# A change to a kernel

A Trainium2 kernel in Tile for eight cores. Each change is traced through the code before it is run; then its result is given, and at the end why.

## The inputs

From the reference program:

~~~python
D_MODEL = 1024
BATCH = 1
SEQ = 512
DEPTH = 1
GRID_W = 64
N_MEM = 256
EPS = 1e-6
ATT_HEADS = 8
ATT_KV_HEADS = 2
ATT_HEAD_DIM = 64
ATT_WIDTH = ATT_HEADS * ATT_HEAD_DIM
KV_WIDTH = ATT_KV_HEADS * ATT_HEAD_DIM
ROPE_THETA = 10000.0
Q_BLOCK = 128
SGU_GROUPS = 4
SGU_WIDTH = 512
SGU_GROUP_CH = SGU_WIDTH // SGU_GROUPS
SGU_CHUNK = 128
IN_COLS = ATT_WIDTH + 2 * KV_WIDTH + 2 * SGU_WIDTH + 2 * D_MODEL
X_HEADS = 4
X_HEAD_DIM = 128
X_WIDTH = X_HEADS * X_HEAD_DIM
N_GROUPS = 4
EXPERTS_PER_GROUP = 4
N_EXPERTS = N_GROUPS * EXPERTS_PER_GROUP
TOP_K = 2
D_EXPERT = 512
kernel_name = "hybrid_gated_gqa_gmlp_hmoe_encoder"
_drawn_inputs = setup_float32
def setup_float32(seed: int = 0) -> dict:
    key = jax.random.key(0)
    ks = iter(jax.random.split(key, 40))
    L = DEPTH
    f32 = jnp.float32
    def nrm(shape, scale):
        return jax.random.normal(next(ks), shape, f32) * scale
    def gain(shape):
        return 1.0 + 0.1 * jax.random.normal(next(ks), shape, f32)
    return {
        'x': nrm((BATCH, SEQ, D_MODEL), 1.0),
        'mem': nrm((BATCH, N_MEM, D_MODEL), 1.0),
        'g_mix': gain((L, D_MODEL)),
        'w_in': nrm((L, D_MODEL, IN_COLS), D_MODEL ** -0.5),
        'g_q': gain((L, ATT_HEAD_DIM)),
        'g_k': gain((L, ATT_HEAD_DIM)),
        'w_att_out': nrm((L, ATT_WIDTH, D_MODEL), ATT_WIDTH ** -0.5),
        'sgu_ln_g': gain((L, SGU_WIDTH)),
        'sgu_ln_b': nrm((L, SGU_WIDTH), 0.02),
        'w_s': nrm((L, SGU_GROUPS, SGU_CHUNK, SGU_CHUNK), 0.5 * SGU_CHUNK ** -0.5),
        'b_s': 1.0 + nrm((L, SGU_GROUPS, SGU_CHUNK), 0.1),
        'w_sgu_out': nrm((L, SGU_WIDTH, D_MODEL), SGU_WIDTH ** -0.5),
        'w_out': nrm((L, D_MODEL, D_MODEL), D_MODEL ** -0.5),
        'g_cross': gain((L, D_MODEL)),
        'g_mem': gain((L, D_MODEL)),
        'w_cq': nrm((L, D_MODEL, X_WIDTH), D_MODEL ** -0.5),
        'w_ckv': nrm((L, D_MODEL, 2 * X_WIDTH), D_MODEL ** -0.5),
        'w_co': nrm((L, X_WIDTH, D_MODEL), X_WIDTH ** -0.5),
        'g_moe': gain((L, D_MODEL)),
        'w_rg': nrm((L, D_MODEL, N_GROUPS), D_MODEL ** -0.5),
        'b_rg': nrm((L, N_GROUPS), 0.01),
        'w_re': nrm((L, D_MODEL, N_EXPERTS), D_MODEL ** -0.5),
        'b_re': nrm((L, N_EXPERTS), 0.01),
        'w_gate': nrm((L, N_EXPERTS, D_MODEL, D_EXPERT), D_MODEL ** -0.5),
        'w_up': nrm((L, N_EXPERTS, D_MODEL, D_EXPERT), D_MODEL ** -0.5),
        'w_down': nrm((L, N_EXPERTS, D_EXPERT, D_MODEL), D_EXPERT ** -0.5),
        'g_final': gain((D_MODEL,)),
    }
def setup_float32(seed=0):
    import zlib
    import numpy as np
    out = dict(_drawn_inputs(seed))
    spreads = {}
    factors = {'g_q': 7.466,
     'g_k': 7.169,
     'sgu_ln_b': 6.183,
     'g_cross': 4.043,
     'b_rg': 20.104,
     'b_re': 12.583}
    for name, (base, spread) in spreads.items():
        noise = np.random.default_rng([zlib.crc32(name.encode()), seed]).standard_normal(out[name].shape)
        drawn = base * np.exp(spread * noise) if base else spread * noise
        out[name] = __import__('jax').numpy.asarray(drawn.astype(out[name].dtype))
    for name, factor in factors.items():
        out[name] = (out[name] * factor).astype(out[name].dtype)
    return out
def setup_inputs():
    return {k: jnp.asarray(v).astype(jnp.bfloat16) for k, v in setup_float32(0).items()}
~~~

## The kernel

This version passes the check below. Parts that the changes do not touch are left out, as marked.

~~~python
import contextlib
import numpy as np
import concourse.bass as bass
from concourse import mybir
AF = mybir.ActivationFunctionType
OP = mybir.AluOpType
AX = mybir.AxisListType
BF = mybir.dt.bfloat16
F32 = mybir.dt.float32
FR = mybir.dt.float32r
G8 = [list(range(8))]
C8 = ("core_a", "core_b", "hbm")
EPS = 1e-6
CAP = 128
def input_shard_spec():
    return {
        "w_ckv": (None, None, C8),
        "sgu_ln_g": (None, C8),
        "sgu_ln_b": (None, C8),
        "w_s": (None, ("core_a", "core_b"), None, None),
        "b_s": (None, ("core_a", "core_b"), None),
        "w_gate": (None, C8, None, None),
        "w_up": (None, C8, None, None),
        "w_down": (None, C8, None, None),
    }
def _rope_tables():
    pos = np.arange(512)
    row = (pos // 64).astype(np.float32)
    col = (pos % 64).astype(np.float32)
    inv = (10000.0 ** (-np.arange(16, dtype=np.float32) / 16)).astype(np.float32)
    ang = np.concatenate([row[:, None] * inv, col[:, None] * inv], axis=1)
    t = np.stack([np.cos(ang) * 8.0, np.sin(ang) * 8.0], axis=1).astype(np.float32)
    return np.ascontiguousarray(t.reshape(4, 128, 2, 32).transpose(1, 0, 2, 3))
def kernel(tc, ins, outs):
    nc = tc.nc
    V, A, P, T, SP = nc.vector, nc.scalar, nc.gpsimd, nc.tensor, nc.sync
    with contextlib.ExitStack() as es:
        sb = es.enter_context(tc.sbuf_pool(name="sb", bufs=1))
        dbl = es.enter_context(tc.sbuf_pool(name="dbl", bufs=2))
        pp = es.enter_context(tc.psum_pool(name="pp", bufs=5))
        pr = es.enter_context(tc.psum_pool(name="pr", bufs=1))
        E_ = mybir.EngineType
# ... lines 43 to 45 left out
        def load(out, src, after=None, depth=3):
            d = SP.dma_start(out=out, in_=src)
            if len(flow) >= depth:
                tc.add_manual_dep(d.ins, flow[-depth].ins.name, sync_dep, reason="paced loads")
            if after is not None:
                tc.add_manual_dep(d.ins, after.ins.name, sync_dep, reason="exchange goes first")
            flow.append(d)
            return d
        nosync = mybir.DependencyInfo(mybir.DependencyClass.NoSync, mybir.DependencyReason.DATA)
        last_pool = []
        def po(inst):
            if last_pool:
                tc.add_manual_dep(inst.ins, last_pool[-1].ins.name, nosync, reason="GpSimd order")
            last_pool.append(inst)
            return inst
        def warm(n):
            for _ in range(n):
                mm(wbank[:], ident[:], wz[:], True, True)
        def S(name, shape, dt=BF, tag=None):
            return sb.tile(list(shape), dt, name=name, tag=tag or name)
        def D(name, shape, dt=F32, tag=None):
            return dbl.tile(list(shape), dt, name=name, tag=tag or name.rstrip("0123456789"))
        def PS(name, shape, dt=F32):
            return pp.tile(list(shape), dt, name=name, tag="ps")
        def coll(dst, src, st, **kw):
            with tc.collective(replica_groups=G8, shared_outs=[dst], sems=1, stream=st) as cc:
                (recv,) = cc.sems
                n = cc.remote_dma_broadcast_einops(dst, src, remote_sem=recv, **kw)
                po(cc.last_trigger)
                cc.wait_inc(recv, n, acquire=[dst])
        def mm(out, l, r, start, stop):
            T.matmul(out, l, r, start=start, stop=stop, skip_group_check=True)
        def rsq(ap, p, n):
            po(P.tensor_tensor(ap, ap, nhalf[0:p, 0:n], OP.pow))
        def ptr3(ap, n):
            return ap.unsqueeze(2).to_broadcast([128, ap.shape[1], n])
        wbank = pr.tile([128, 512], F32, name="wbank", tag="wbank")
        ident = S("ident", [128, 128])
        P.memset(ident[:], 1.0)
        P.affine_select(out=ident[:], in_=ident[:], compare_op=OP.is_equal, fill=0.0, base=0, pattern=[[-1, 128]], channel_multiplier=1)
        gm8 = S("gm8", [8, 128])
        A.dma_start(out=gm8[:], in_=ins["g_mix"][0].rearrange("(k p) -> k p", p=128))
        x = ins["x"][0]
        xt = [S(f"xt{i}", [128, 1024]) for i in range(4)]
        for i in range(4):
            SP.dma_start(out=xt[i][:], in_=x[i * 128:(i + 1) * 128, :])
        pid = SP.partition_id()
        wv = ins["w_in"][0].rearrange("(k p) c -> p k c", p=128)
        wA = S("wA", [128, 5, 8, 64])
        offs = [pid * 64, pid // 4 * 64 + 512, pid * 64 + 1280, pid // 4 * 64 + 640, pid * 64 + 768]
        for n in range(5):
            SP.dma_start(out=wA[:, n], in_=wv[:, :, bass.ds(offs[n], 64)])
        wG = S("wG", [128, 8, 256])
        SP.dma_start(out=wG[:], in_=wv[:, :, bass.ds(pid * 256 + 1792, 256)])
        rope_d = nc.inline_tensor(_rope_tables(), name="rope_tab")
        rope = S("rope", [128, 4, 2, 32], F32)
        gqk = S("gqk", [128, 2, 64])
        A.dma_start(out=gqk[:, 0], in_=ins["g_q"][0:1, :].partition_broadcast(128))
        A.dma_start(out=gqk[:, 1], in_=ins["g_k"][0:1, :].partition_broadcast(128))
        A.dma_start(out=rope[:], in_=rope_d[:])
        nhalf = S("nhalf", [128, 8], F32)
# ... lines 107 to 113 left out
        wsr = S("wsr", [128, 128])
        SP.dma_start(out=wsr[:], in_=ins["w_s"][0, 0])
        bsc = S("bsc", [128, 1])
        SP.dma_start(out=bsc[:], in_=ins["b_s"][0].rearrange("o p -> p o"))
        gsw = S("gsw", [128, 2, 64])
        gv2 = gqk[:].rearrange("p a (j t) -> p a j t", t=2)
        gs2 = gsw[:].rearrange("p a (j t) -> p a j t", t=2)
        po(P.tensor_scalar(gs2[:, :, :, 0], gv2[:, :, :, 1], -1.0, None, OP.mult))
        po(P.tensor_copy(gs2[:, :, :, 1], gv2[:, :, :, 0]))
        TA = S("TA", [128, 4, 2, 64], F32)
        TB = S("TB", [128, 4, 2, 64], F32)
        for a in range(2):
            for n, (tab, gg) in enumerate(((TA, gqk), (TB, gsw))):
                for t in range(2):
                    po(P.tensor_tensor(tab[:, :, a].rearrange("p i (j t) -> p i j t", t=2)[:, :, :, t], rope[:, :, n],
                                       gg[:, a].rearrange("p (j t) -> p j t", t=2)[:, :, t].unsqueeze(1).to_broadcast([128, 4, 32]), OP.mult))
        gv = S("gv", [32, 128])
        for n, nm in enumerate(["g_cross", "g_moe", "g_mem"]):
            SP.dma_start(out=gv[n * 8:n * 8 + 8, :], in_=ins[nm][0].rearrange("(k p) -> k p", p=128))
        SP.dma_start(out=gv[24:32, :], in_=ins["g_final"].rearrange("(k p) -> k p", p=128))
        mt = [S(f"mt{i}", [128, 1024]) for i in range(2)]
        for i in range(2):
            load(mt[i][:], ins["mem"][0, i * 128:(i + 1) * 128, :])
        wckv = S("wckv", [128, 8, 128])
        load(wckv[:], ins["w_ckv"][0].rearrange("(k p) c -> p k c", p=128))
        wAS = S("wAS", [128, 8, 1024])
        for h in range(4):
            for nm, p0 in (("w_att_out", 0), ("w_sgu_out", 64)):
                load(wAS[p0:p0 + 64, 2 * h:2 * h + 2], ins[nm][0, 128 * h:128 * h + 128].rearrange("(k p) c -> p k c", p=64))
        xown = S("xown", [64, 1024])
        SP.dma_start(out=xown[:], in_=x[bass.ds(pid * 64, 64), :])
        wOut = S("wOut", [128, 8, 1024])
        def load_out(h, after=None):
            load(wOut[:, h:h + 1], ins["w_out"][0, 128 * h:128 * h + 128].rearrange("(k p) c -> p k c", p=128), after=after)
        for h in range(6):
            load_out(h)
        idr = S("idr", [128, 128], FR)
        V.tensor_copy(idr[:], ident[:])
        wz = S("wz", [128, 512])
        V.memset(wz[:], 0.0)
        onr = S("onr", [128, 128], FR)
        V.tensor_scalar(onr[:], ident[:], 0.0, 1.0, OP.mult, OP.add)
        ones = S("ones", [128, 128])
        V.memset(ones[:], 1.0)
        gps = PS("gps", [128, 8], BF)
        T.transpose(gps[:], gm8[:], ident[:8, :8])
        gmx = S("gmx", [128, 8], F32)
        V.tensor_copy(gmx[:], gps[:])
        xT = S("xT", [128, 8, 512], FR)
        ss = S("ss", [128, 4], F32)
        def sumsq(eng, i):
            jk = D(f"jk{i}", [128, 1024], BF, tag="jk")
            if eng is A:
                A.activation(jk[:], xt[i][:], AF.Square, accum_out=ss[:, i:i + 1])
            else:
                V.scalar_tensor_tensor(jk[:], xt[i][:], 1.0, xt[i][:], OP.mult, OP.mult, accum_out=ss[:, i:i + 1])
        wB = S("wB", [128, 8, 5, 64], FR)
        def conv(eng, n):
            return (eng.copy if eng is A else eng.tensor_copy)(wB[:, :, n], wA[:, n])
        for i in range(4):
            ps = PS(f"tx{i}", [128, 8, 128], BF)
            for k in range(8):
                T.transpose(ps[:, k], xt[i][:, k * 128:(k + 1) * 128], ident[:])
            V.tensor_tensor(xT[:, :, i * 128:(i + 1) * 128], ps[:], ptr3(gmx[:], 128), OP.mult)
        sumsq(A, 0)
        conv(A, 0)
        sumsq(A, 1)
        conv(A, 1)
        sumsq(A, 2)
        conv(A, 4)
        sumsq(A, 3)
        po(conv(P, 2))
        po(conv(P, 3))
        warm(5)
        mx_ = S("mx_", [128, 4], F32)
        V.tensor_scalar(mx_[:], ss[:], 1.0 / 1024, EPS, OP.mult, OP.add)
        e64 = S("e64", [128, 4], F32)
        V.tensor_scalar(e64[:], mx_[:], 64 * EPS, None, OP.mult)
        rsm = S("rsm", [128, 4], F32)
        po(P.tensor_tensor(rsm[:], mx_[:], nhalf[:, 0:4], OP.pow))
        wH = S("wH", [128, 8, 256], FR)
        rsh = S("rsh", [128, 4], F32)
        po(P.tensor_scalar(rsh[:], rsm[:], 0.5, None, OP.mult))
        po(P.tensor_copy(wH[:, 0:4], wG[:, 0:4]))
        gsv = S("gsv", [128, 4, 64], F32)
        gu = S("gu", [128, 4, 64])
        vb = S("vb", [128, 4, 64])
        st = S("st", [128, 4, 2], F32)
        ssq = S("ssq", [128, 4, 2], F32)
        qk = S("qk", [128, 4, 2, 64], FR)
        t1s = []
        def normed(i, a):
            V.tensor_tensor(qk[:, i, a], t1s[i][:, a], ssq[:, i, a:a + 1].to_broadcast([128, 64]), OP.mult)
        for i in range(4):
# ... lines 208 to 210 left out
            t1 = dbl.tile([128, 2, 64], F32, name=f"t1{i}", tag="t1", bufs=4)
# ... lines 212 to 218 left out
            for a in (1, 0):
                jq = D(f"js{i}{a}", [128, 64], BF, tag="jq")
                A.activation(jq[:], z[:, a * 64:a * 64 + 64], AF.Square, accum_out=ssq[:, i, a:a + 1])
            A.activation(gsv[:, i], z[:, 128:192], AF.Gelu_apprx_tanh, scale=rsm[:, i:i + 1], accum_out=st[:, i, 0:1])
            A.activation(gu[:, i], z[:, 256:320], AF.Gelu_apprx_tanh, scale=rsm[:, i:i + 1])
            A.activation(vb[:, i], z[:, 192:256], AF.Copy, scale=rsm[:, i:i + 1])
            V.tensor_tensor(t1[:], t1[:], t2[:], OP.add)
            t1s.append(t1)
            if i % 2 == 1:
                V.tensor_tensor(ssq[:, i - 1:i + 1], ssq[:, i - 1:i + 1], e64[:, i - 1:i + 1].unsqueeze(2).to_broadcast([128, 2, 2]), OP.add)
                rsq(ssq[:, i - 1:i + 1].rearrange("p a b -> p (a b)"), 128, 4)
                if i == 1:
                    po(P.tensor_copy(wH[:, 4:8], wG[:, 4:8]))
            if i == 2:
                for a in (1, 0):
                    normed(0, a)
                    normed(1, a)
        A.activation(dum[:], nhalf[:], AF.Exp)
        for i in range(4):
            jv = D(f"jv{i}", [128, 64], tag="jv")
            V.scalar_tensor_tensor(jv[:], gsv[:, i], 1.0, gsv[:, i], OP.mult, OP.mult, accum_out=st[:, i, 1:2])
        stR = S("stR", [128, 8, 8], F32)
        coll(stR[:], st[:].rearrange("p i a -> p (i a)"), "st", repeat="R p f -> S p R f")
        wsT = S("wsT", [128, 128])
        gps2 = PS("gps2", [128, 32], BF)
        gT = S("gT", [128, 32], F32)
        qT = S("qT", [64, 512], FR)
        kT = S("kT", [64, 512], FR)
        tq = pr.tile([128, 512], FR, name="tq", tag="res0")
        tk = pr.tile([128, 512], FR, name="tk", tag="res1")
        def turned(b, a, dst, ps, cp):
            sl = slice(b * 256, b * 256 + 256)
            for i in (2 * b, 2 * b + 1):
                T.transpose(ps[0:64, i * 128:(i + 1) * 128], qk[:, i, a], idr[:])
            cp(dst[:, sl], ps[0:64, sl])
        gth = [S(f"gth{b}", [128, 2, 256]) for b in range(2)]
        def gate_mm(i, z):
            for k in range(8):
                mm(z, xT[:, k, i * 128:(i + 1) * 128], wH[:, k], k == 0, k == 7)
        def gate_act(i, z):
            A.activation(gth[i // 2][:, i % 2], z, AF.Tanh, scale=rsh[:, i:i + 1])
        zg0 = PS("zg0", [128, 2, 256])
        gate_mm(0, zg0[:, 0])
        turned(0, 1, kT, tk, A.copy)
        turned(0, 0, qT, tq, V.tensor_copy)
        gate_mm(1, zg0[:, 1])
        gate_act(0, zg0[:, 0])
        gate_act(1, zg0[:, 1])
        T.transpose(gps2[:], gv[:], ident[:32, :32])
        V.tensor_copy(gT[:], gps2[:])
        def gcol(n):
            return gT[:, n * 8:(n + 1) * 8]
        wckg = S("wckg", [128, 8, 128])
        po(P.tensor_tensor(wckg[:], wckv[:], ptr3(gcol(2), 128), OP.mult))
        zg1 = PS("zg1", [128, 256])
        gate_mm(2, zg1[:])
        gate_act(2, zg1[:])
        for a in (1, 0):
            normed(2, a)
            normed(3, a)
        turned(1, 1, kT, tk, A.copy)
        turned(1, 0, qT, tq, V.tensor_copy)
        snd1 = S("snd1", [128, 8, 2, 64])
        snd2 = S("snd2", [128, 8, 64])
        PT = S("PT", [128, 4, 512])
        osg = S("osg", [128, 4, 128])
        oP = pr.tile([128, 4, 64], F32, name="oP", tag="res0")
        ssx, pes, sms, nms = [], [], [], []
        for i in range(4):
            s = PS(f"s{i}", [128, 512])
            mm(s[:], qT[:, i * 128:(i + 1) * 128], kT[:], True, True)
            ssx.append(s)
        zg2 = pr.tile([128, 256], F32, name="zg2", tag="res1")
        gate_mm(3, zg2[:])
        def att_m(i):
            nm = D(f"nm{i}", [128, 1], tag="nm")
            V.tensor_reduce(nm[:], ssx[i][:], AX.X, OP.max)
            V.tensor_scalar(nm[:], nm[:], -0.125, None, OP.mult)
            pe = D(f"pe{i}", [128, 512], BF, tag="pe")
            sm = dbl.tile([128, 1], F32, name=f"sm{i}", tag="sm", bufs=4)
            A.activation(pe[:], ssx[i][:], AF.Exp, bias=nm[:], scale=0.125, accum_out=sm[:])
            pes.append(pe)
            sms.append(sm)
        def att_n(i):
            tp = PS(f"pt{i}", [128, 4, 128], BF)
            for j in range(4):
                T.transpose(tp[:, j], pes[i][:, j * 128:(j + 1) * 128], ident[:])
            A.copy(PT[:, :, i * 128:(i + 1) * 128], tp[:])
        def att_v(i):
            for j in range(4):
                mm(oP[:, i], PT[:, j, i * 128:(i + 1) * 128], vb[:, j], j == 0, j == 3)
        def att_o(i):
            V.reciprocal(sms[i][:], sms[i][:])
            V.tensor_scalar(osg[:, i, 0:64], oP[:, i], sms[i][:], None, OP.mult)
        s4 = S("s4", [128, 8], F32)
        mu2 = S("mu2", [128, 4], F32)
        var = S("var", [128, 4], F32)
        vn0 = S("vn0", [128, 4, 64], F32)
        vn = S("vn", [128, 4, 64])
        sts = s4[:].rearrange("p (i a) -> p i a", a=2)
        att_m(0)
        att_m(1)
        gate_act(3, zg2[:])
        att_n(0)
        V.tensor_reduce(s4[:], stR[:].rearrange("p r f -> p f r"), AX.X, OP.add)
        V.tensor_scalar(s4[:], s4[:], 1.0 / 512, None, OP.mult)
        V.tensor_tensor(mu2[:], sts[:, :, 0], sts[:, :, 0], OP.mult)
        V.tensor_tensor(var[:], sts[:, :, 1], mu2[:], OP.subtract)
        V.tensor_scalar(var[:], var[:], 0.0, EPS, OP.max, OP.add)
        rsq(var[:], 128, 4)
        po(P.tensor_tensor(vn0[:], gsv[:], sts[:, :, 0:1].to_broadcast([128, 4, 64]), OP.subtract))
        po(P.tensor_tensor(vn0[:], vn0[:], lng[:].unsqueeze(1).to_broadcast([128, 4, 64]), OP.mult))
        att_m(2)
        att_v(0)
        att_n(1)
        att_m(3)
        att_v(1)
        att_n(2)
        wps = pr.tile([128, 128], BF, name="wps", tag="res1")
        T.transpose(wps[:], wsr[:], ident[:])
        V.tensor_copy(wsT[:], wps[:])
        att_v(2)
        att_n(3)
        for i in range(4):
            V.scalar_tensor_tensor(vn[:, i], vn0[:, i], var[:, i:i + 1], lnb[:], OP.mult, OP.add)
        att_v(3)
        vm = pr.tile([128, 256], F32, name="vm", tag="res1")
        mm(vm[:], wsT[:], vn[:].rearrange("p a c -> p (a c)"), True, True)
        bsf = S("bsf", [128, 1], F32)
        V.tensor_copy(bsf[:], bsc[:])
        for i in range(4):
            att_o(i)
        V.scalar_tensor_tensor(osg[:, :, 64:128], vm[:].rearrange("p (a c) -> p a c", c=64), bsf[:], gu[:], OP.add, OP.mult)
        sT = PS("sT", [128, 512], BF)
        for i in range(4):
            T.transpose(sT[:, i * 128:(i + 1) * 128], osg[:, i], ident[:])
        o_ready = V.tensor_copy(snd2[:].rearrange("p s t -> p (s t)"), sT[:])
        rcv2 = S("rcv2", [128, 8, 64])
        coll(rcv2[:], snd2[:], "o", rearrange="R p S t -> S p R t")
        for a in range(2):
            ps = PS(f"gt{a}", [128, 512], BF)
            for i in range(4):
                T.transpose(ps[:, i * 128:(i + 1) * 128], gth[i // 2][:, i % 2, a * 128:(a + 1) * 128], ident[:])
            V.tensor_scalar(snd1[:, :, a], ps[:].rearrange("p (s t) -> p s t", t=64), 0.5, 0.5, OP.mult, OP.add)
        rcv1 = S("rcv1", [128, 8, 2, 64])
        coll(rcv1[:], snd1[:], "g", rearrange="R p S a t -> S p R a t")
        for h in range(6, 8):
            load_out(h)
        wCq = S("wCq", [128, 8, 512])
        wCo = S("wCo", [128, 4, 1024])
        for h in range(2):
            load(wCq[:, 4 * h:4 * h + 4], ins["w_cq"][0, 512 * h:512 * h + 512].rearrange("(k p) c -> p k c", p=128), after=o_ready if h == 0 else None)
        for h in range(2):
            load(wCo[:, 2 * h:2 * h + 2], ins["w_co"][0, 256 * h:256 * h + 256].rearrange("(k p) c -> p k c", p=128))
        selt = np.zeros((8, 1, 32), np.float32)
        for c in range(8):
            selt[c, 0, 2 * c] = 1.0
            selt[c, 0, 16 + 2 * c + 1] = 1.0
        sel_d = nc.inline_tensor(selt, name="sel_tab")
        sel = S("sel", [128, 2, 16], F32)
        SP.dma_start(out=sel[:].rearrange("p a b -> p (a b)"),
                     in_=sel_d[bass.ds(pid, 1)].rearrange("o p f -> (o p) f").partition_broadcast(128))
        brt = S("brt", [64, 20])
        SP.dma_start(out=brt[:, 0:4], in_=ins["b_rg"][0:1, :].partition_broadcast(64))
# ... lines 383 to 387 left out
        wu = S("wu", [128, 2, 8, 512], tag="xT")
        def load_exp(w, nm, e, after=None):
            n = w.shape[2] // 4
            for h in range(4):
                load(w[:, e, h * n:h * n + n], ins[nm][0, e, h * n * 128:(h + 1) * n * 128].rearrange("(k p) f -> p k f", p=128), after=after)
                after = None
# ... lines 394 to 396 left out
        P.memset(utri[:], 1.0)
        P.affine_select(out=utri[:], in_=utri[:], compare_op=OP.is_gt, fill=0.0, base=0, pattern=[[1, 128]], channel_multiplier=-1)
        onem = S("onem", [128, 1])
        P.memset(onem[:], 1.0 / 1024)
        iot = S("iot", [128, 128])
        P.iota(iot[:], pattern=[[1, 128]], base=1, channel_multiplier=0, allow_small_or_imprecise_dtypes=True)
        mss = S("mss", [128, 2], F32)
        jm = [D(f"mjk{i}", [128, 1024], BF, tag="jk") for i in range(2)]
        mT = S("mT", [128, 8, 256], tag="wA")
        res = [pr.tile([128, 4, 64], F32, name=f"res{b}", tag=f"res{b}") for b in range(2)]
        for ct in range(8):
            mm(res[ct // 4][:, ct % 4], xown[:, ct * 128:(ct + 1) * 128], ident[:64, :64], ct % 4 == 0, False)
        for i in range(2):
            ps = PS(f"mtp{i}", [128, 8, 128], BF)
            for k in range(8):
                T.transpose(ps[:, k], mt[i][:, k * 128:(k + 1) * 128], ident[:])
            (A.copy if i == 0 else V.tensor_copy)(mT[:, :, i * 128:(i + 1) * 128], ps[:])
        for i in range(2):
            A.activation(jm[i][:], mt[i][:], AF.Square, accum_out=mss[:, i:i + 1])
        warm(2)
        m1 = S("m1", [128, 8, 64], F32, tag="TB")
        m2 = S("m2", [128, 8, 64], F32, tag="xt1")
        mg = S("mg", [128, 8, 64])
# ... lines 420 to 422 left out
        for h in range(2):
            ya = PS(f"ya{h}", [128, 4, 64])
            yb = PS(f"yb{h}", [128, 4, 64])
            for k in range(8):
                for c4 in range(4):
                    ct = 4 * h + c4
                    mm(ya[:, c4], wAS[0:64, k, ct * 128:(ct + 1) * 128], rcv2[0:64, k], k == 0 and c4 == 0, k == 7)
                    mm(yb[:, c4], wAS[64:128, k, ct * 128:(ct + 1) * 128], rcv2[64:128, k], k == 0 and c4 == 0, k == 7)
            hs_ = slice(4 * h, 4 * h + 4)
            V.tensor_tensor(m1[:, hs_], ya[:], gts[:, 4 * h:4 * h + 4], OP.mult)
            V.tensor_tensor(m2[:, hs_], yb[:], gts[:, 8 + 4 * h:12 + 4 * h], OP.mult)
            V.tensor_tensor(mg[:, hs_], m1[:, hs_], m2[:, hs_], OP.add)
        V.tensor_scalar(mss[:], mss[:], 1.0 / 1024, EPS, OP.mult, OP.add)
        rsq(mss[:], 128, 2)
        mdg = S("mdg", [128, 2, 128], FR)
        for i in range(2):
            A.activation(mdg[:, i], ident[:], AF.Copy, scale=mss[:, i:i + 1])
        mrp = PS("mrp", [128, 256])
        kvp = PS("kvp", [128, 256])
        for k in range(8):
            mm(kvp[:], wckg[:, k], mT[:, k], k == 0, k == 7)
        for i in range(2):
            mm(mrp[:, i * 128:(i + 1) * 128], onr[:], mdg[:, i], True, True)
        mrs = S("mrs", [128, 256], F32)
        A.copy(mrs[:], mrp[:])
        V.tensor_tensor(kvs[:], kvp[:], mrs[:], OP.mult)
        coll(kv[:], kvs[:], "kv", repeat="R p f -> S p R f")
        for k in range(4):
            for ct in range(8):
                mm(res[ct // 4][:, ct % 4], wOut[:, k, ct * 128:(ct + 1) * 128], mg[:, k], False, False)
        for b in range(2):
            for k in range(4, 8):
                for c4 in range(4):
                    ct = 4 * b + c4
                    mm(res[b][:, c4], wOut[:, k, ct * 128:(ct + 1) * 128], mg[:, k], False, k == 7)
        def split(g, dg_, dq):
            def xg_(b):
                V.tensor_tensor(dg_[:, 4 * b:4 * b + 4], res[b][:], g[:, 4 * b:4 * b + 4].unsqueeze(2).to_broadcast([128, 4, 64]), OP.mult)
            def xq_(b):
                A.activation(dq[:, 4 * b:4 * b + 4], res[b][:], AF.Square)
            xg_(0)
            xg_(1)
            xq_(0)
            xq_(1)
# ... lines 467 to 543 left out
        hall = S("hall", [128, 4, 1024], tag="wAS")
# ... lines 545 to 571 left out
        V.tensor_scalar(c0[:], mef, m8[:, 0:1], None, OP.is_equal)
        V.tensor_scalar(den[:], e1[:], 1.0, gsum[:], OP.add, OP.mult)
        w0 = S("w0", [64, 1], F32)
        V.reciprocal(w0[:], den[:])
        V.tensor_scalar(c1[:], mef, m8[:, 1:2], e1[:], OP.is_equal, OP.mult)
        V.tensor_tensor(c0[:], c0[:], c1[:], OP.add)
        c_ready = V.tensor_scalar(cs[:, 0:16], c0[:], w0[:], None, OP.mult)
        cw = S("cw", [128, 4, 18], F32)
        coll(cw[:], cs[:], "c", repeat="R (q j) f -> S (R q) j f", sizes=dict(j=4))
        A.activation(dum[:], nhalf[:], AF.Silu)
        wd = S("wd", [128, 2, 4, 1024], tag="wOut")
        warm(13)
        load_exp(wg, "w_gate", 1, after=c_ready)
        load_exp(wu, "w_up", 1)
        load_exp(wd, "w_down", 0)
        load_exp(wd, "w_down", 1)
        wt = S("wt", [128, 4, 2, 16], F32)
        wo = S("wo", [128, 4, 2], F32)
        for e in range(2):
            V.tensor_tensor(wt[:, :, e], cw[:, :, 0:16], sel[:, e].unsqueeze(1).to_broadcast([128, 4, 16]), OP.mult)
        V.tensor_reduce(wo[:], wt[:], AX.X, OP.add)
        msk = S("msk", [128, 4, 2])
        V.tensor_scalar(msk[:], wo[:], 0.0, None, OP.is_gt)
        pos = PS("pos", [128, 4, 2])
        mm(pos[:].rearrange("p j e -> p (j e)"), utri[:], msk[:].rearrange("p j e -> p (j e)"), True, False)
        for j in range(3):
            n = 3 - j
            mm(pos[:, j + 1:4], ones[:], msk[:, j:j + 1].to_broadcast([128, n, 2]), False, j == 2)
        psel = S("psel", [128, 4, 2], F32)
        V.scalar_tensor_tensor(psel[:], pos[:], 1.0, msk[:], OP.add, OP.mult)
        wm = S("wm", [128, 4, 2])
        P.tensor_tensor(wm[:], wo[:], cw[:, :, 17:18].to_broadcast([128, 4, 2]), OP.mult)
        Pr = S("Pr", [128, 4, 2, CAP], tag="rope")
        for j in (2, 3, 0, 1):
            for e in range(2):
                (P if j == 2 and e == 0 or j == 3 and e == 1 else V).tensor_scalar(Pr[:, j, e], iot[:, 0:CAP], psel[:, j, e:e + 1], cw[:, j, 16:17], OP.is_equal, OP.mult)
        xe = S("xe", [128, 8, 2, CAP])
        for d2 in range(4):
            ps = PS(f"ga{d2}", [128, 2, 2 * CAP])
            for dd in range(2):
                dt = 2 * d2 + dd
                for j in (0, 1, 2, 3):
                    mm(ps[:, dd], hall[:, j, dt * 128:(dt + 1) * 128], Pr[:, j].rearrange("p e c -> p (e c)"), j == 0, j == 3)
            dst = xe[:, 2 * d2:2 * d2 + 2].rearrange("p a e c -> p a (e c)")
            if d2 % 2 == 0:
                V.tensor_copy(dst, ps[:])
            else:
                A.copy(dst, ps[:])
        ye = S("ye", [128, 2, 1024], tag="PT")
        PwT = S("PwT", [128, 2, 512], tag="snd1")
        gus = []
        sw = S("sw", [128, 2], F32)
        wps_ = PS("swp", [128, 2])
        for e in range(2):
            tp = PS(f"pw{e}", [128, 4, 128], BF)
            for j in range(4):
                T.transpose(tp[:, j], Pr[:, j, e], ident[:])
            V.tensor_copy(PwT[:, e], tp[:].rearrange("p a b -> p (a b)"))
            for j in range(4):
                mm(wps_[:, e:e + 1], Pr[:, j, e], wm[:, j, e:e + 1], j == 0, j == 3)
# ... lines 632 to 698 left out
~~~

## The check

Each version is built for the chip and then run in the instruction-level simulator with its race detector on. The run must end, and the outputs must be finite and agree with the reference within bounds. A version can fail by a data race, a semaphore race, a deadlock, NaN or inf, wrong values, a read of memory that it has not written, or a refusal by the build. The simulator fills memory that was never written with NaN and refuses most reads of bytes that still belong to an earlier tile. Tile gives a tile its slot at its first write; tiles of one tag take their slots in the order in which the code first writes them, while other ready work may be reordered; a deadlock over slots is found when the kernel is built.

## Change 1, to the kernel above

~~~diff
--- before.py
+++ after.py
@@ -90,6 +90,7 @@
         for i in range(4):
             SP.dma_start(out=xt[i][:], in_=x[i * 128:(i + 1) * 128, :])
         pid = SP.partition_id()
+        vid = V.partition_id()
         wv = ins["w_in"][0].rearrange("(k p) c -> p k c", p=128)
         wA = S("wA", [128, 5, 8, 64])
         offs = [pid * 64, pid // 4 * 64 + 512, pid * 64 + 1280, pid // 4 * 64 + 640, pid * 64 + 768]
@@ -122,11 +123,16 @@
         po(P.tensor_copy(gs2[:, :, :, 1], gv2[:, :, :, 0]))
         TA = S("TA", [128, 4, 2, 64], F32)
         TB = S("TB", [128, 4, 2, 64], F32)
+        wB = S("wB", [128, 8, 5, 64], FR)
+        def conv(eng, n):
+            return (eng.copy if eng is A else eng.tensor_copy)(wB[:, :, n], wA[:, n])
         for a in range(2):
             for n, (tab, gg) in enumerate(((TA, gqk), (TB, gsw))):
                 for t in range(2):
                     po(P.tensor_tensor(tab[:, :, a].rearrange("p i (j t) -> p i j t", t=2)[:, :, :, t], rope[:, :, n],
                                        gg[:, a].rearrange("p (j t) -> p j t", t=2)[:, :, t].unsqueeze(1).to_broadcast([128, 4, 32]), OP.mult))
+            if a == 0:
+                po(conv(P, 2))
         gv = S("gv", [32, 128])
         for n, nm in enumerate(["g_cross", "g_moe", "g_mem"]):
             SP.dma_start(out=gv[n * 8:n * 8 + 8, :], in_=ins[nm][0].rearrange("(k p) -> k p", p=128))
@@ -145,7 +151,7 @@
         wOut = S("wOut", [128, 8, 1024])
         def load_out(h, after=None):
             load(wOut[:, h:h + 1], ins["w_out"][0, 128 * h:128 * h + 128].rearrange("(k p) c -> p k c", p=128), after=after)
-        for h in range(6):
+        for h in range(3):
             load_out(h)
         idr = S("idr", [128, 128], FR)
         V.tensor_copy(idr[:], ident[:])
@@ -167,23 +173,19 @@
                 A.activation(jk[:], xt[i][:], AF.Square, accum_out=ss[:, i:i + 1])
             else:
                 V.scalar_tensor_tensor(jk[:], xt[i][:], 1.0, xt[i][:], OP.mult, OP.mult, accum_out=ss[:, i:i + 1])
-        wB = S("wB", [128, 8, 5, 64], FR)
-        def conv(eng, n):
-            return (eng.copy if eng is A else eng.tensor_copy)(wB[:, :, n], wA[:, n])
         for i in range(4):
             ps = PS(f"tx{i}", [128, 8, 128], BF)
             for k in range(8):
                 T.transpose(ps[:, k], xt[i][:, k * 128:(k + 1) * 128], ident[:])
             V.tensor_tensor(xT[:, :, i * 128:(i + 1) * 128], ps[:], ptr3(gmx[:], 128), OP.mult)
+        conv(V, 3)
+        conv(V, 4)
         sumsq(A, 0)
         conv(A, 0)
         sumsq(A, 1)
         conv(A, 1)
         sumsq(A, 2)
-        conv(A, 4)
         sumsq(A, 3)
-        po(conv(P, 2))
-        po(conv(P, 3))
         warm(5)
         mx_ = S("mx_", [128, 4], F32)
         V.tensor_scalar(mx_[:], ss[:], 1.0 / 1024, EPS, OP.mult, OP.add)
@@ -224,15 +226,16 @@
             A.activation(vb[:, i], z[:, 192:256], AF.Copy, scale=rsm[:, i:i + 1])
             V.tensor_tensor(t1[:], t1[:], t2[:], OP.add)
             t1s.append(t1)
-            if i % 2 == 1:
-                V.tensor_tensor(ssq[:, i - 1:i + 1], ssq[:, i - 1:i + 1], e64[:, i - 1:i + 1].unsqueeze(2).to_broadcast([128, 2, 2]), OP.add)
-                rsq(ssq[:, i - 1:i + 1].rearrange("p a b -> p (a b)"), 128, 4)
+            lo_ = {1: 0, 2: 2, 3: 3}.get(i)
+            if lo_ is not None:
+                n_ = i + 1 - lo_
+                V.tensor_tensor(ssq[:, lo_:i + 1], ssq[:, lo_:i + 1], e64[:, lo_:i + 1].unsqueeze(2).to_broadcast([128, n_, 2]), OP.add)
+                rsq(ssq[:, lo_:i + 1].rearrange("p a b -> p (a b)"), 128, 2 * n_)
                 if i == 1:
                     po(P.tensor_copy(wH[:, 4:8], wG[:, 4:8]))
-            if i == 2:
-                for a in (1, 0):
-                    normed(0, a)
-                    normed(1, a)
+        for a in (1, 0):
+            normed(0, a)
+            normed(1, a)
         A.activation(dum[:], nhalf[:], AF.Exp)
         for i in range(4):
             jv = D(f"jv{i}", [128, 64], tag="jv")
@@ -261,65 +264,60 @@
         gate_mm(0, zg0[:, 0])
         turned(0, 1, kT, tk, A.copy)
         turned(0, 0, qT, tq, V.tensor_copy)
-        gate_mm(1, zg0[:, 1])
-        gate_act(0, zg0[:, 0])
-        gate_act(1, zg0[:, 1])
-        T.transpose(gps2[:], gv[:], ident[:32, :32])
-        V.tensor_copy(gT[:], gps2[:])
-        def gcol(n):
-            return gT[:, n * 8:(n + 1) * 8]
-        wckg = S("wckg", [128, 8, 128])
-        po(P.tensor_tensor(wckg[:], wckv[:], ptr3(gcol(2), 128), OP.mult))
-        zg1 = PS("zg1", [128, 256])
-        gate_mm(2, zg1[:])
-        gate_act(2, zg1[:])
         for a in (1, 0):
             normed(2, a)
             normed(3, a)
+        gate_mm(1, zg0[:, 1])
+        T.transpose(gps2[:], gv[:], ident[:32, :32])
         turned(1, 1, kT, tk, A.copy)
         turned(1, 0, qT, tq, V.tensor_copy)
+        V.tensor_copy(gT[:], gps2[:])
+        gate_act(0, zg0[:, 0])
+        gate_act(1, zg0[:, 1])
         snd1 = S("snd1", [128, 8, 2, 64])
         snd2 = S("snd2", [128, 8, 64])
         PT = S("PT", [128, 4, 512])
         osg = S("osg", [128, 4, 128])
         oP = pr.tile([128, 4, 64], F32, name="oP", tag="res0")
-        ssx, pes, sms, nms = [], [], [], []
+        ssx, pes = [], []
         for i in range(4):
             s = PS(f"s{i}", [128, 512])
             mm(s[:], qT[:, i * 128:(i + 1) * 128], kT[:], True, True)
             ssx.append(s)
-        zg2 = pr.tile([128, 256], F32, name="zg2", tag="res1")
-        gate_mm(3, zg2[:])
+        sms = S("sms", [128, 4], F32)
+        zg1 = pr.tile([128, 2, 256], F32, name="zg1", tag="res1")
+        gate_mm(2, zg1[:, 0])
+        gate_mm(3, zg1[:, 1])
+        def gcol(n):
+            return gT[:, n * 8:(n + 1) * 8]
+        wckg = S("wckg", [128, 8, 128])
         def att_m(i):
             nm = D(f"nm{i}", [128, 1], tag="nm")
             V.tensor_reduce(nm[:], ssx[i][:], AX.X, OP.max)
             V.tensor_scalar(nm[:], nm[:], -0.125, None, OP.mult)
             pe = D(f"pe{i}", [128, 512], BF, tag="pe")
-            sm = dbl.tile([128, 1], F32, name=f"sm{i}", tag="sm", bufs=4)
-            A.activation(pe[:], ssx[i][:], AF.Exp, bias=nm[:], scale=0.125, accum_out=sm[:])
+            A.activation(pe[:], ssx[i][:], AF.Exp, bias=nm[:], scale=0.125, accum_out=sms[:, i:i + 1])
             pes.append(pe)
-            sms.append(sm)
-        def att_n(i):
+        def att_n(i, cp):
             tp = PS(f"pt{i}", [128, 4, 128], BF)
             for j in range(4):
                 T.transpose(tp[:, j], pes[i][:, j * 128:(j + 1) * 128], ident[:])
-            A.copy(PT[:, :, i * 128:(i + 1) * 128], tp[:])
+            cp(PT[:, :, i * 128:(i + 1) * 128], tp[:])
         def att_v(i):
             for j in range(4):
                 mm(oP[:, i], PT[:, j, i * 128:(i + 1) * 128], vb[:, j], j == 0, j == 3)
-        def att_o(i):
-            V.reciprocal(sms[i][:], sms[i][:])
-            V.tensor_scalar(osg[:, i, 0:64], oP[:, i], sms[i][:], None, OP.mult)
+        mT = S("mT", [128, 8, 256], tag="wA")
+        def mem_t(i):
+            ps = PS(f"mtp{i}", [128, 8, 128], BF)
+            for k in range(8):
+                T.transpose(ps[:, k], mt[i][:, k * 128:(k + 1) * 128], ident[:])
+            return lambda: A.copy(mT[:, :, i * 128:(i + 1) * 128], ps[:])
         s4 = S("s4", [128, 8], F32)
         mu2 = S("mu2", [128, 4], F32)
         var = S("var", [128, 4], F32)
         vn0 = S("vn0", [128, 4, 64], F32)
         vn = S("vn", [128, 4, 64])
         sts = s4[:].rearrange("p (i a) -> p i a", a=2)
-        att_m(0)
-        att_m(1)
-        gate_act(3, zg2[:])
-        att_n(0)
         V.tensor_reduce(s4[:], stR[:].rearrange("p r f -> p f r"), AX.X, OP.add)
         V.tensor_scalar(s4[:], s4[:], 1.0 / 512, None, OP.mult)
         V.tensor_tensor(mu2[:], sts[:, :, 0], sts[:, :, 0], OP.mult)
@@ -328,27 +326,37 @@
         rsq(var[:], 128, 4)
         po(P.tensor_tensor(vn0[:], gsv[:], sts[:, :, 0:1].to_broadcast([128, 4, 64]), OP.subtract))
         po(P.tensor_tensor(vn0[:], vn0[:], lng[:].unsqueeze(1).to_broadcast([128, 4, 64]), OP.mult))
+        att_m(0)
+        att_m(1)
+        att_n(0, A.copy)
         att_m(2)
+        att_m(3)
+        mc0 = mem_t(0)
+        att_n(1, V.tensor_copy)
         att_v(0)
-        att_n(1)
-        att_m(3)
+        att_n(2, V.tensor_copy)
         att_v(1)
-        att_n(2)
+        mc1 = mem_t(1)
+        att_n(3, V.tensor_copy)
+        gate_act(2, zg1[:, 0])
+        gate_act(3, zg1[:, 1])
+        att_v(2)
+        mc0()
+        mc1()
+        po(P.tensor_tensor(wckg[:], wckv[:], ptr3(gcol(2), 128), OP.mult))
         wps = pr.tile([128, 128], BF, name="wps", tag="res1")
         T.transpose(wps[:], wsr[:], ident[:])
         V.tensor_copy(wsT[:], wps[:])
-        att_v(2)
-        att_n(3)
         for i in range(4):
             V.scalar_tensor_tensor(vn[:, i], vn0[:, i], var[:, i:i + 1], lnb[:], OP.mult, OP.add)
-        att_v(3)
+        bsf = S("bsf", [128, 1], F32)
+        V.tensor_copy(bsf[:], bsc[:])
+        V.reciprocal(sms[:], sms[:])
         vm = pr.tile([128, 256], F32, name="vm", tag="res1")
         mm(vm[:], wsT[:], vn[:].rearrange("p a c -> p (a c)"), True, True)
-        bsf = S("bsf", [128, 1], F32)
-        V.tensor_copy(bsf[:], bsc[:])
-        for i in range(4):
-            att_o(i)
+        att_v(3)
         V.scalar_tensor_tensor(osg[:, :, 64:128], vm[:].rearrange("p (a c) -> p a c", c=64), bsf[:], gu[:], OP.add, OP.mult)
+        V.tensor_tensor(osg[:, :, 0:64], oP[:], sms[:].unsqueeze(2).to_broadcast([128, 4, 64]), OP.mult)
         sT = PS("sT", [128, 512], BF)
         for i in range(4):
             T.transpose(sT[:, i * 128:(i + 1) * 128], osg[:, i], ident[:])
@@ -362,12 +370,12 @@
             V.tensor_scalar(snd1[:, :, a], ps[:].rearrange("p (s t) -> p s t", t=64), 0.5, 0.5, OP.mult, OP.add)
         rcv1 = S("rcv1", [128, 8, 2, 64])
         coll(rcv1[:], snd1[:], "g", rearrange="R p S a t -> S p R a t")
-        for h in range(6, 8):
-            load_out(h)
+        for h in range(3, 8):
+            load_out(h, after=o_ready if h == 4 else None)
         wCq = S("wCq", [128, 8, 512])
         wCo = S("wCo", [128, 4, 1024])
         for h in range(2):
-            load(wCq[:, 4 * h:4 * h + 4], ins["w_cq"][0, 512 * h:512 * h + 512].rearrange("(k p) c -> p k c", p=128), after=o_ready if h == 0 else None)
+            load(wCq[:, 4 * h:4 * h + 4], ins["w_cq"][0, 512 * h:512 * h + 512].rearrange("(k p) c -> p k c", p=128))
         for h in range(2):
             load(wCo[:, 2 * h:2 * h + 2], ins["w_co"][0, 256 * h:256 * h + 256].rearrange("(k p) c -> p k c", p=128))
         selt = np.zeros((8, 1, 32), np.float32)
@@ -402,18 +410,19 @@
         P.iota(iot[:], pattern=[[1, 128]], base=1, channel_multiplier=0, allow_small_or_imprecise_dtypes=True)
         mss = S("mss", [128, 2], F32)
         jm = [D(f"mjk{i}", [128, 1024], BF, tag="jk") for i in range(2)]
-        mT = S("mT", [128, 8, 256], tag="wA")
+        for i in range(2):
+            A.activation(jm[i][:], mt[i][:], AF.Square, accum_out=mss[:, i:i + 1])
+        V.tensor_scalar(mss[:], mss[:], 1.0 / 1024, EPS, OP.mult, OP.add)
+        rsq(mss[:], 128, 2)
+        mdg = S("mdg", [128, 2, 128], FR)
+        for i in range(2):
+            A.activation(mdg[:, i], ident[:], AF.Copy, scale=mss[:, i:i + 1])
         res = [pr.tile([128, 4, 64], F32, name=f"res{b}", tag=f"res{b}") for b in range(2)]
         for ct in range(8):
             mm(res[ct // 4][:, ct % 4], xown[:, ct * 128:(ct + 1) * 128], ident[:64, :64], ct % 4 == 0, False)
-        for i in range(2):
-            ps = PS(f"mtp{i}", [128, 8, 128], BF)
-            for k in range(8):
-                T.transpose(ps[:, k], mt[i][:, k * 128:(k + 1) * 128], ident[:])
-            (A.copy if i == 0 else V.tensor_copy)(mT[:, :, i * 128:(i + 1) * 128], ps[:])
-        for i in range(2):
-            A.activation(jm[i][:], mt[i][:], AF.Square, accum_out=mss[:, i:i + 1])
-        warm(2)
+        kvp = PS("kvp", [128, 256])
+        for k in range(8):
+            mm(kvp[:], wckg[:, k], mT[:, k], k == 0, k == 7)
         m1 = S("m1", [128, 8, 64], F32, tag="TB")
         m2 = S("m2", [128, 8, 64], F32, tag="xt1")
         mg = S("mg", [128, 8, 64])
@@ -432,15 +441,7 @@
             V.tensor_tensor(m1[:, hs_], ya[:], gts[:, 4 * h:4 * h + 4], OP.mult)
             V.tensor_tensor(m2[:, hs_], yb[:], gts[:, 8 + 4 * h:12 + 4 * h], OP.mult)
             V.tensor_tensor(mg[:, hs_], m1[:, hs_], m2[:, hs_], OP.add)
-        V.tensor_scalar(mss[:], mss[:], 1.0 / 1024, EPS, OP.mult, OP.add)
-        rsq(mss[:], 128, 2)
-        mdg = S("mdg", [128, 2, 128], FR)
-        for i in range(2):
-            A.activation(mdg[:, i], ident[:], AF.Copy, scale=mss[:, i:i + 1])
         mrp = PS("mrp", [128, 256])
-        kvp = PS("kvp", [128, 256])
-        for k in range(8):
-            mm(kvp[:], wckg[:, k], mT[:, k], k == 0, k == 7)
         for i in range(2):
             mm(mrp[:, i * 128:(i + 1) * 128], onr[:], mdg[:, i], True, True)
         mrs = S("mrs", [128, 256], F32)
@@ -580,43 +581,39 @@
         coll(cw[:], cs[:], "c", repeat="R (q j) f -> S (R q) j f", sizes=dict(j=4))
         A.activation(dum[:], nhalf[:], AF.Silu)
         wd = S("wd", [128, 2, 4, 1024], tag="wOut")
-        warm(13)
+        warm(19)
         load_exp(wg, "w_gate", 1, after=c_ready)
         load_exp(wu, "w_up", 1)
         load_exp(wd, "w_down", 0)
         load_exp(wd, "w_down", 1)
-        wt = S("wt", [128, 4, 2, 16], F32)
-        wo = S("wo", [128, 4, 2], F32)
-        for e in range(2):
-            V.tensor_tensor(wt[:, :, e], cw[:, :, 0:16], sel[:, e].unsqueeze(1).to_broadcast([128, 4, 16]), OP.mult)
-        V.tensor_reduce(wo[:], wt[:], AX.X, OP.add)
+        wo = cw[:, :, bass.ds(vid * 2, 2)]
         msk = S("msk", [128, 4, 2])
-        V.tensor_scalar(msk[:], wo[:], 0.0, None, OP.is_gt)
+        V.tensor_scalar(msk[:], wo, 0.0, None, OP.is_gt)
         pos = PS("pos", [128, 4, 2])
         mm(pos[:].rearrange("p j e -> p (j e)"), utri[:], msk[:].rearrange("p j e -> p (j e)"), True, False)
         for j in range(3):
             n = 3 - j
             mm(pos[:, j + 1:4], ones[:], msk[:, j:j + 1].to_broadcast([128, n, 2]), False, j == 2)
+        warm(4)
         psel = S("psel", [128, 4, 2], F32)
         V.scalar_tensor_tensor(psel[:], pos[:], 1.0, msk[:], OP.add, OP.mult)
         wm = S("wm", [128, 4, 2])
-        P.tensor_tensor(wm[:], wo[:], cw[:, :, 17:18].to_broadcast([128, 4, 2]), OP.mult)
         Pr = S("Pr", [128, 4, 2, CAP], tag="rope")
-        for j in (2, 3, 0, 1):
+        for j in range(4):
             for e in range(2):
-                (P if j == 2 and e == 0 or j == 3 and e == 1 else V).tensor_scalar(Pr[:, j, e], iot[:, 0:CAP], psel[:, j, e:e + 1], cw[:, j, 16:17], OP.is_equal, OP.mult)
+                (P if j == 3 else V).tensor_scalar(Pr[:, j, e], iot[:, 0:CAP], psel[:, j, e:e + 1], cw[:, j, 16:17], OP.is_equal, OP.mult)
+        V.tensor_tensor(wm[:], wo, cw[:, :, 17:18].to_broadcast([128, 4, 2]), OP.mult)
         xe = S("xe", [128, 8, 2, CAP])
+        gas = [PS(f"ga{d2}", [128, 2, 2 * CAP]) for d2 in range(4)]
+        for j in range(4):
+            for dt in range(8):
+                mm(gas[dt // 2][:, dt % 2], hall[:, j, dt * 128:(dt + 1) * 128], Pr[:, j].rearrange("p e c -> p (e c)"), j == 0 and dt % 2 == 0, j == 3)
         for d2 in range(4):
-            ps = PS(f"ga{d2}", [128, 2, 2 * CAP])
-            for dd in range(2):
-                dt = 2 * d2 + dd
-                for j in (0, 1, 2, 3):
-                    mm(ps[:, dd], hall[:, j, dt * 128:(dt + 1) * 128], Pr[:, j].rearrange("p e c -> p (e c)"), j == 0, j == 3)
             dst = xe[:, 2 * d2:2 * d2 + 2].rearrange("p a e c -> p a (e c)")
             if d2 % 2 == 0:
-                V.tensor_copy(dst, ps[:])
+                V.tensor_copy(dst, gas[d2][:])
             else:
-                A.copy(dst, ps[:])
+                A.copy(dst, gas[d2][:])
         ye = S("ye", [128, 2, 1024], tag="PT")
         PwT = S("PwT", [128, 2, 512], tag="snd1")
         gus = []
~~~

### Trace

1. The hunks in order.
 - `vid = V.partition_id()`: a register on the Vector engine.
 - `wB` and `conv` move up; `conv(P, 2)` runs inside the table loop, 3 and 4 go to V.
 - Six early `load_out` calls become three.
 - The `ssq` batches become rows 0–1, 2, 3; the first `normed` calls move after the loop.
 - Gates 2 and 3 share `zg1` (tag res1); `gps2` is written later.
 - `sms` is one [128,4] tile; `att_m/n/v` are reordered; memory transposes `mtp0/1` (tag ps) enter attention, `mT` (tag wA) filled by `mc0/mc1`.
 - `wckg` moves; `load_out(3..7)` comes late, h=4 after `o_ready`.
 - `mss`, `mdg`, `kvp` move ahead of `ya/yb`.
 - `wo` becomes a dynamic slice of `cw`; `wm` goes to V, both `Pr` of j=3 to P.
 - Gather: four `ga` tiles open together, start only at `j == 0 and dt % 2 == 0`. Warm counts change.

2. wB. Does every column have a writer before the z matmuls? A writes 0 and 1, P writes 2, V writes 3 and 4: five of five. `conv(P, 2)` reads `wA[:, 2]`, whose DMA `SP.dma_start(out=wA[:, n], ...)` stands earlier. V casting bf16 into FR is an ordinary copy to a 4-byte SBUF dtype. `conv` does not capture anything defined later than its new place. Closed.

3. ssq. i=0: none. i=1: lo_=0, n_=2, 4 values. i=2: lo_=2, n_=1, `ssq[:, 2:3]` with `e64` broadcast to [128,1,2], rsq over 2 columns. i=3: lo_=3, n_=1. Rows 0,1,2,3 are each handled once, and `nhalf` has 8 columns. `normed(0..1)` then reads scaled rows 0–1 and `t1s[0..1]`; t1 has bufs=4 for four tiles, so none has to be given up inside the loop. `normed(2..3)` precedes `turned(1, ...)`. Closed.

4. Tag ps (5 slots) up to the scores. First writes: zg0, gps2, s0, s1, s2, s3. The sixth needs an earlier release: gps2 is freed by `V.tensor_copy(gT[:], gps2[:])` and zg0 by the two `gate_act`, all written before the scores and dependent on no score. So s3 takes a freed slot, and pt0 the other.

5. Attention, tag ps onwards: pt0, mtp0, pt1, pt2, mtp1, pt3, sT. mtp0 is held until `mc0()`, mtp1 until `mc1()`, both after `gate_act(3, ...)`. Can the late copies starve the rest? When mtp0 needs a slot, s0 is freed by Exp 0; pt1 takes that of s1; pt2 that of pt0 or s2, freed by the A copy or Exp 2; mtp1 and pt3 take the remaining two of those, s3's, or pt1's. At most two slots are pinned by mtp, and three cycle. sT needs one of pt1..pt3, freed by V copies. No wait leads back to mc0.

6. Tag pe (bufs=2) is the sharper question. Order in code: `att_m(0)`, `att_m(1)`, `att_n(0, A.copy)`, `att_m(2)`, `att_m(3)`, mem_t(0), `att_n(1, ...)`. pe2 takes pe0's slot after the transposes of att_n(0). pe3 is first written by Exp 3, before in code the transposes that read pe1. Is that a cycle? Exp 3 waits for pe1's release, hence for the TensorE transposes of att_n(1). Those need pe1 (Exp 1, done), and slot pt1. TensorE reaches them after `mem_t(0)`, which needs `mt[0]`, `ident` and s0's or another free slot; pt1 needs s1's slot, freed by Exp 1. None needs Exp 3. On ScalarE, Exp 0, Exp 1, pt0's copy and Exp 2 stand ahead of Exp 3, and none waits for it. att_n(1)'s drain is now on V: `V.tensor_copy`, after the nm3 reduce, which needs s3 and nm1's slot, freed by Exp 1. Thus att_n(1) can be issued while Exp 3 waits. With slots given at the first write and other ready work free to go, the inversion costs a stall, not a cycle.

7. pr tags. res1: tk, zg1, wps, vm, res1. zg1 is first written after `turned(1, 1, ...)`; wps after `gate_act(2)` and `gate_act(3)` in code; the vm matmul after `V.tensor_copy(wsT...)`. res0: tq, oP, res0; oP is read by the one `V.tensor_tensor(osg[:, :, 0:64], oP[:], ...)`. ScalarE's gate_acts do not wait on wps. zg1 is 2×256×4 = 2048 bytes, one bank; gate_mm(3)'s start clears bits while group 2 is already complete. The Trainium skill's PSUM page says first_mm clears bits and not data, so the first half stays. Reads by ScalarE against TensorE writes in this bank carry tracked dependencies. oP: four groups one after another, the same argument; att_v(3) following the vm matmul changes another bank only.

8. sms. Exp i writes column i; `V.reciprocal(sms[:], sms[:])` is after att_m(3) in code, so four columns are written. The broadcast product has one PSUM input and one SBUF input, legal on V. `osg` columns 0–63 and 64–127 are both written before sT. `PT` columns i are written before att_v(i) each time: att_n(0)/att_v(0), att_n(1)/att_v(1), att_n(2) and att_n(3)/att_v(2), att_v(3).

9. mT and wckg. mT takes wA's slot after all five convs, 4096 bytes in 5120. `wckg` reads `gcol(2)` of gT, written earlier in code. On P it stands before the "o" trigger in the `po` chain; its inputs wckv (loaded early) and gT depend on no receive. The "st" trigger precedes every wait on stR, so each core sends before it waits.

10. Loads. `load_out(4)` waits for `o_ready`; o_ready needs mem, w_s, b_s and the earlier DMAs, none of which lies behind it in code. All eight wOut rows are loaded before the `res` matmuls in code, and wd reuses wOut later. No cycle.

11. kvp ahead of ya/yb: kvp, ya0, yb0, ya1, yb1 fill five slots; mrp needs ya0's, freed by `V.tensor_tensor(m1...)`, which does not need kvp to end. mss and mdg have their inputs in order: Square, scale, pow, Copy; jm takes the jk slots after the sumsq junk.

12. Dynamic wo. Core c reads columns 2c and 2c+1; the removed `selt` selected 2c for e=0 and 2c+1 for e=1, so the sums are the same values. Core 7: 14..15, inside 18 columns, 4-byte elements. Both users, msk and wm, are on V, the engine holding vid; the former P use of `wo` is moved accordingly. `sel` is left loaded and unread, which harms no bytes. Uses of `wo` in the left-out tail cannot be judged. wm is written before `mm(wps_...)`.

13. Gather. For each bank: j=0, even dt, start clears the bank; odd dt, j=0, start false, finds clear bits and overwrites, as the PSUM page allows for disjoint columns where first_mm is only on the first matmul there. j=1..3 add to both halves. Last trip j=3, dt=7 ends ga3. Four banks plus pos make five; pos is freed by psel, before any Pr. pw0 takes that slot, swp one that a ga copy frees. Pr j=0..3 all have writers; P touches SBUF only.

14. Weighing: no missing writer, wrong index or bit clear was found. The riskiest access is pe3's slot claim ahead of pe1's last reader; it closes because the transposes in `att_n(1, V.tensor_copy)` depend on nothing after Exp 1 on ScalarE but Exp 2 and pt0's copy at most. Remaining doubt is the register slice on V and unseen uses of `wo`. The forecast is a pass.

Verdict before the run: it passes the check (chance of passing: 80 in 100).

### Result

The version passed the check.

## Why change 1 passed

A near version deadlocked:

~~~text
concourse.bass_interp.DeadlockException: Deadlock detected!
Tile hall_1083 (needed by I-1085, InstRemoteDMABroadcastHostgenTriggerAnt from kernel.py::71) is waiting for a slot of tag 'wAS' of pool 'sb' (bufs=1); all of that tag's slots are held by wAS_177.
Tile gps2_394 (needed by I-468, InstMatmult from kernel.py::289) is waiting for a slot of tag 'wbank' of pool 'pr' (bufs=1); all of that tag's slots are held by wbank_108.
If the tiles on a line above must be live at the same time, raise bufs= for their tag or give some of them another tag.
[cut]
~~~

From that version to this one:

~~~diff
--- before.py
+++ after.py
@@ -244,5 +244,5 @@
         coll(stR[:], st[:].rearrange("p i a -> p (i a)"), "st", repeat="R p f -> S p R f")
         wsT = S("wsT", [128, 128])
-        gps2 = pr.tile([128, 32], BF, name="gps2", tag="wbank")
+        gps2 = PS("gps2", [128, 32], BF)
         gT = S("gT", [128, 32], F32)
         qT = S("qT", [64, 512], FR)
@@ -269,6 +269,8 @@
             normed(3, a)
         gate_mm(1, zg0[:, 1])
+        T.transpose(gps2[:], gv[:], ident[:32, :32])
         turned(1, 1, kT, tk, A.copy)
         turned(1, 0, qT, tq, V.tensor_copy)
+        V.tensor_copy(gT[:], gps2[:])
         gate_act(0, zg0[:, 0])
         gate_act(1, zg0[:, 1])
@@ -287,5 +289,4 @@
         gate_mm(2, zg1[:, 0])
         gate_mm(3, zg1[:, 1])
-        T.transpose(gps2[:], gv[:], ident[:32, :32])
         def gcol(n):
             return gT[:, n * 8:(n + 1) * 8]
@@ -343,5 +344,4 @@
         mc0()
         mc1()
-        V.tensor_copy(gT[:], gps2[:])
         po(P.tensor_tensor(wckg[:], wckv[:], ptr3(gcol(2), 128), OP.mult))
         wps = pr.tile([128, 128], BF, name="wps", tag="res1")
~~~

The place that could most easily have broken is the slot of `gps2`. In the near version it is `pr.tile([128, 32], BF, name="gps2", tag="wbank")`, in a pool with `bufs=1`. The message says that I-468, an InstMatmult, waits for a slot of tag 'wbank' held by wbank_108.

That tile is the target of every `warm(n)`. The code still calls `warm(19)` and `warm(4)` far below the transposition, so `wbank` is not finished when `gps2` first needs the slot. The rule comes from the message and the code: with `bufs=1`, a tile cannot take its slot before the holder's last access. Those accesses are TensorE work written after the waiting transposition, so likely they stand behind it. The other line, `hall` waiting for `wAS`, is likely a consequence: the `ya`/`yb` matmuls that read `wAS` are later TensorE work. The message is cut, so the full cycle is not printed.

Here `gps2 = PS("gps2", [128, 32], BF)` draws on five `ps` slots. `V.tensor_copy(gT[:], gps2[:])` now follows `turned(1, 0, ...)`, ahead of the scores, so its release depends on no score, and s3, the sixth tile, can find a slot. Keeping the copy after `mc1()` with the `ps` tag was not run.

On a chip. No chip run of this version is shown, and a pass in the simulator leaves that open.

The trace in hindsight. The forecast was right. Step 4 bears on it: zg0, gps2 and s0 to s3 make six tiles for five slots, and it names `V.tensor_copy(gT[:], gps2[:])` as the release of gps2, beside the two `gate_act` for zg0. Step 1 is false where it says "`gps2` is written later": on TensorE the transposition follows `gate_mm(1, ...)` before and after the change, and only its copy to `gT` moves behind `turned(1, ...)`. Step 12 is false where it calls `selt` removed: the diff keeps `selt` and the load of `sel`, and drops only the products with `sel` and their reduction. The other recounts agree: zg1 fills 2048 bytes, mT 4096 of 5120, and core 7 reads columns 14 and 15 of 18. Step 12's remark that `sel` is unread, and later uses of `wo`, rest on left-out lines. The pass settles, for the check, the pe3/pe1 inversion of step 6 and the register slice on V.

To carry over. When a tile is moved to another tag of a one-slot pool, look for every later access to the tile that holds the slot, scratch targets such as `wbank` included. If any is written after the new tile's first write on the same engine, check for a build-time slot deadlock.
